# A change to a kernel

A Trainium2 kernel in Tile. Each change is traced through the code before it is run; then its result is given, and at the end why.

## The inputs

From the reference program:

~~~python
D_MODEL = 1024
BATCH = 1
SEQ = 256
DEPTH = 2
GRID_W = 64
CTX_LEN = 256
N_MIXERS = 2
N_A = (DEPTH + 1) // 2
N_B = DEPTH // 2
N_MOD = 9
D_FF = 2816
CONV_DIM = D_MODEL
CONV_W = 3
MLA_HEADS = 8
QK_NOPE = 128
QK_ROPE = 64
QK_HEAD = QK_NOPE + QK_ROPE
V_HEAD = 128
Q_LORA = 256
KV_LORA = 128
ROPE_BASE = 10000.0
QK_SCALE = QK_HEAD ** -0.5
Q_BLOCK = 128
EPS = 1e-6
kernel_name = "hybrid_shortconv_mla_macaron_dit"
_drawn_inputs = setup_inputs
def setup_inputs(seed: int = 0) -> dict:
    key = jax.random.key(seed)
    ks = jax.random.split(key, 24)
    f32 = jnp.float32
    def nrm(k, shape, scale):
        return jax.random.normal(k, shape, f32) * scale
    def gain(k, shape):
        return 1.0 + 0.1 * jax.random.normal(k, shape, f32)
    D = D_MODEL
    return {
        "x": nrm(ks[0], (BATCH, SEQ, D), 1.0),
        "c": nrm(ks[1], (BATCH, D), 1.0),
        "ctx": nrm(ks[2], (BATCH, CTX_LEN, D), 1.0),
        "c_ctx": nrm(ks[3], (D,), 1.0),
        "w_mod": nrm(ks[4], (DEPTH, D, N_MOD * D), 0.5 * D ** -0.5),
        "b_mod": nrm(ks[5], (DEPTH, N_MOD * D), 0.02),
        "g_norm": gain(ks[6], (DEPTH, 3, D)),
        "ffn_w1": nrm(ks[7], (DEPTH, 2, D, D_FF), D ** -0.5),
        "ffn_w3": nrm(ks[8], (DEPTH, 2, D, D_FF), D ** -0.5),
        "ffn_w2": nrm(ks[9], (DEPTH, 2, D_FF, D), D_FF ** -0.5),
        "sc_w_in": nrm(ks[10], (N_A, D, 3 * CONV_DIM), D ** -0.5),
        "sc_conv": nrm(ks[11], (N_A, CONV_W, CONV_DIM), CONV_W ** -0.5),
        "sc_w_out": nrm(ks[12], (N_A, CONV_DIM, D), CONV_DIM ** -0.5),
        "mla_w_a": nrm(ks[13], (N_B, D, Q_LORA + KV_LORA + QK_ROPE), D ** -0.5),
        "mla_g_qa": gain(ks[14], (N_B, Q_LORA)),
        "mla_w_uq": nrm(ks[15], (N_B, Q_LORA, MLA_HEADS * QK_HEAD), Q_LORA ** -0.5),
        "mla_g_kva": gain(ks[16], (N_B, KV_LORA)),
        "mla_w_ukv": nrm(ks[17], (N_B, KV_LORA, MLA_HEADS * (QK_NOPE + V_HEAD)), KV_LORA ** -0.5),
        "mla_g_q": gain(ks[18], (N_B, QK_HEAD)),
        "mla_g_k": gain(ks[19], (N_B, QK_HEAD)),
        "mla_w_o": nrm(ks[20], (N_B, MLA_HEADS * V_HEAD, D), (MLA_HEADS * V_HEAD) ** -0.5),
    }
def setup_inputs(seed=0):
    import zlib
    import numpy as np
    out = dict(_drawn_inputs(seed))
    spreads = {}
    factors = {'ctx': 3.897, 'mla_g_qa': 8.0, 'mla_g_kva': 8.0, 'mla_g_q': 8.0, 'mla_g_k': 8.0}
    for name, (base, spread) in spreads.items():
        noise = np.random.default_rng([zlib.crc32(name.encode()), seed]).standard_normal(out[name].shape)
        drawn = base * np.exp(spread * noise) if base else spread * noise
        out[name] = __import__('jax').numpy.asarray(drawn.astype(out[name].dtype))
    for name, factor in factors.items():
        out[name] = (out[name] * factor).astype(out[name].dtype)
    return out
~~~

## The kernel

This version passes the check below. Parts that the changes do not touch are left out, as marked.

~~~python
from contextlib import ExitStack, contextmanager
import numpy as np
import concourse.bass as bass
import concourse.tile as tile
from concourse import mybir
from concourse._compat import with_exitstack
F32 = mybir.dt.float32
F32R = mybir.dt.float32r
AF = mybir.ActivationFunctionType
ALU = mybir.AluOpType
AX = mybir.AxisListType
P = 128
D = 1024
ND = D // P
NLAT = 256
NCTX = 256
T = NLAT + NCTX
DEPTH = 2
NMOD = 9
DFF = 2816
NF = DFF // P
PARTS = ((0, 7), (7, 14), (14, 22))
GMAX = 8
HEADS = 8
QK_NOPE = 128
QK_ROPE = 64
QK_HEAD = QK_NOPE + QK_ROPE
V_HEAD = 128
Q_LORA = 256
KV_LORA = 128
QK_SCALE = QK_HEAD ** -0.5
KR_N = KV_LORA + QK_ROPE
FIRST_ORDER = """
g0 R0 h00 l00 r0 x0 f0 Y0 h01 l01 R1 Y1 U0 A00
n1 h10 h11 h20 h21 l10 l11 g1 r1 x1 U1 A10 l20 l21 f1 a1 y1 U2 A20 A01
n2 g2 r2 A11 x2 f2 a2 n3 y2 A21 A02 a3 y3
g3 r3 A12 x3 f3 n4 a4 y4 h02 h03 l02 l03 A22 A03 A13 A23 n5 a5 y5 h12 h13 l12 l13 h22 h23 l22 l23 A04
g4 r4 A14 n6 x4 f4 a6 n7 y6 A24 A05 a7 y7 A15 A25 q Z A06 A07 A16 A17 A26 A27
"""
FIRST_MOD = ((0, 1), (1, 1), (2, 2), (4, 2), (6, 2))
MLA_ORDER = """L0 Q01 Q00 Q02 L1 R N0 n0 n1 T1 Q12 T0 Q10 n2 n3 Q11 N1 X1 n4 n5 D0 n6 n7 D1 D2 D3 D4 D5 D6 O0 D7 U K00 L2 L3 K10 T2 T3 V0 X3 K20 K30 O1 V1 V2 V3 H K31 K21 K11 K01"""
FILL = (5, 14, 1, 6, 0)
EPS = 1e-6
GRID_W = 64
ROPE_BASE = 10000.0
LAT = (0, NLAT)
CTX = (NLAT, T)
ALL = (0, T)
V_BMOD = 0
V_GN = V_BMOD + DEPTH * NMOD * ND
V_CONV = V_GN + DEPTH * 3 * ND
V_GQA = V_CONV + 3 * ND
V_GKVA = V_GQA + 2
V_GQN = V_GKVA + 1
V_GKN = V_GQN + 1
V_GQR = V_GKN + 1
V_GKR = V_GQR + 64
V_N = V_GKR + 64
NB = 3
RAWB = 2
MODB = 4
EARLY = ("gh", "gl", None, "gh")
NROW = 16
CP = 32
MOD_US = 8.0
WCOLS = 16 * P
NZ = NLAT + 2
ZCUT = 3
class Kern:
    def __init__(self, ctx, tc, a, out):
        self.ctx, self.tc, self.nc, self.a, self.out = ctx, tc, tc.nc, a, out
        pool = lambda name, bufs=1, **k: ctx.enter_context(tc.tile_pool(name=name, bufs=bufs, **k))
        self.const = pool("const")
        self.big = pool("big")
        self.wp = pool("wp", NB)
        self.rawp = pool("rawp", RAWB)
        self.tmp = pool("tmp", 2)
        self.psum = pool("psum", 8, space=bass.MemoryType.PSUM)
        self.n = 0
    def nm(self, s):
        self.n += 1
        return f"{s}_{self.n}"
    @contextmanager
    def in_order(self):
# ... lines 85 to 90 left out
        for i in traced[at:]:
            if i.engine in prev:
                self.tc.add_manual_dep(
# ... lines 94 to 97 left out
    def mmps(self):
        return self.psum.tile([P, T], F32, tag="mm", name=self.nm("mm"))
    def plan(self):
        a = self.a
        u = []
        def ffn(l, s):
            for i, (f0, f1) in enumerate(PARTS):
                for f in range(f0, f1):
                    u.append((a["w13"][l, s, f], 16 * P))
                for d in range(ND // 2):
                    u.append((a[f"w2_{i}"][l, s, d], 2 * (f1 - f0) * P))
        ffn(0, 0)
        for ch in range(ND):
# ... lines 111 to 130 left out
    def dma_to(self, j):
        while self.dma_pos < min(j, len(self.units)):
            ap, n = self.units[self.dma_pos]
            t = self.rawp.tile([P, WCOLS], F32, tag="raw", name=self.nm("raw"))
            self.nc.sync.dma_start(t[:, :n], ap)
            self.raw[self.dma_pos] = t
            self.dma_pos += 1
    def wslot(self):
        return [self.wp.tile([P, WCOLS], F32R, tag=t, name=self.nm(t)) for t in ("wh", "wl")]
    def conv_unit(self, j, fine=False):
        if j >= len(self.units):
            return
        n = self.units[j][1]
        self.dma_to(j + 1)
        raw = self.raw.pop(j)
        h, l = self.wslot()
        step = n // (4 if fine else 2) // P * P
        for b0 in range(0, n, step):
            b1 = min(b0 + step, n)
            self.nc.scalar.copy(h[:, b0:b1], raw[:, b0:b1])
            self.nc.vector.tensor_tensor(
                l[:, b0:b1], raw[:, b0:b1], h[:, b0:b1].bitcast(F32), ALU.subtract
            )
        self.ready[j] = (h, l)
        if not self.hold:
            self.dma_to(j + 1 + RAWB)
    def take(self):
        i = self.pos
        self.pos += 1
        return (i,) + self.ready.pop(i)
    def done(self, u, fine=False):
        self.conv_unit(u[0] + NB, fine)
    def mm3(self, ps, c, u, b, x, k, start, stop):
        _, wh, wl = u
        xh, xl = x
        o = ps[:, c[0]:c[1]]
        b = slice(b * P, (b + 1) * P)
        mm = self.nc.tensor.matmul
        mm(o, wh[:, b], xh[:, k, c[0]:c[1]], start=start, stop=False)
        mm(o, wl[:, b], xh[:, k, c[0]:c[1]], start=False, stop=False)
        mm(o, wh[:, b], xl[:, k, c[0]:c[1]], start=False, stop=stop)
    def group(self, ps, c, u, b0, x, ks):
        for n, k in enumerate(ks):
            self.mm3(ps, c, u, b0 + k, x, k, n == 0, n == len(ks) - 1)
    def split(self, src, h, l, scale=None):
        if scale is None:
            self.nc.scalar.copy(h, src)
            self.nc.vector.tensor_tensor(l, src, h.bitcast(F32), ALU.subtract)
        else:
            self.nc.scalar.activation(h, src, AF.Copy, scale=scale)
            self.nc.vector.scalar_tensor_tensor(l, src, scale, h.bitcast(F32), ALU.mult, ALU.subtract)
    def mod_setup(self):
        nc = self.nc
        self.mod = self.const.tile([P, DEPTH, NMOD * ND, 2], F32, name="mod")
        self.fin = self.const.tile([P, DEPTH, NMOD * ND, 2], F32, name="fin")
        self.mod_order = []
        for l in range(DEPTH):
            for js in ((0, 1), (2,), (3, 4), (5,), (6, 7), (8,)):
                for c in range(ND):
                    for j in js:
                        self.mod_order.append((l, j, c))
        self.mod_pos = NROW
        self.mod_dma = 0
        self.mod_tiles = {}
        self.credit = 0.0
    def mod_dma_to(self, j):
        while self.mod_dma < min(j, len(self.mod_order)):
            i = self.mod_dma
            if i < 16 and EARLY[i // 4]:
                if i % 4 == 0:
                    self.early = self.big.tile([P, 4, D], F32, tag=EARLY[i // 4], name=self.nm("early"))
                t = self.early[:, i % 4, :]
            else:
                t = self.gp.tile([P, D], F32, tag="wm", name=self.nm("wm"), bufs=MODB)
            self.nc.sync.dma_start(t, self.a["wmod"][i])
            self.mod_tiles[i] = t
            self.mod_dma += 1
    def mod_step(self):
        if self.mod_pos >= len(self.mod_order):
            return
        nc = self.nc
        i = self.mod_pos
        self.mod_pos += 1
        l, j, c = self.mod_order[i]
        m = j * ND + c
        b = self.vec[:, V_BMOD + l * NMOD * ND + m:V_BMOD + l * NMOD * ND + m + 1]
        self.mod_dma_to(i + 1)
        w = self.mod_tiles.pop(i)
        for cond in range(2):
            o = self.mod[:, l, m, cond:cond + 1]
            junk = self.gp.tile([P, D], F32, tag="junk", name=self.nm("junk"), bufs=1)
            ins = nc.vector.tensor_tensor_reduce(
                junk, w, self.crow[:, cond, :], 1.0, 0.0, ALU.mult, ALU.add, o
            )
            self.tc.keep_in_program_order(ins)
        if not self.hold:
            self.mod_dma_to(i + 1 + MODB)
        src, dst = self.mod[:, l, m, :], self.fin[:, l, m, :]
        if j in (1, 4, 7):
            g = V_GN + (l * 3 + j // 3) * ND + c
            nc.vector.tensor_scalar(dst, src, b, 1.0, ALU.add, ALU.add)
            nc.vector.tensor_scalar(dst, dst, self.vec[:, g:g + 1], None, ALU.mult)
        elif j in (2, 8):
            nc.vector.tensor_scalar(dst, src, b, 0.5, ALU.add, ALU.mult)
        else:
            nc.vector.tensor_scalar(dst, src, b, None, ALU.add)
    def mod_rows(self, g):
        nc = self.nc
        c, n = FIRST_MOD[g]
        ws = [self.mod_tiles.pop(i) for i in range(2 * c, 2 * (c + n))]
        pr = self.mmps()
        for k in range(ND):
            for q, w in enumerate(ws):
                nc.tensor.matmul(
                    pr[q * CP:(q + 1) * CP, 0:P], self.cTp[:, k, :], w[:, k * P:(k + 1) * P],
                    start=k == 0, stop=k == ND - 1, tile_position=(0, q * CP))
        self.mrow = pr
    def mod_copy(self, g):
        row = self.gp.tile([P, P], F32, tag="row", name=self.nm("row"), bufs=1)
        m = 2 * CP * FIRST_MOD[g][1]
        self.nc.scalar.copy(row[0:m, :], self.mrow[0:m, 0:P])
        self.mrow = row
    def mod_turn(self, g):
        pc = self.mmps()
        m = 2 * CP * FIRST_MOD[g][1]
        self.nc.tensor.transpose(pc[:, 0:m], self.mrow[0:m, :], self.ident[0:m, 0:m])
        self.mrow = pc
    def mod_fin(self, g):
        nc = self.nc
        c, n = FIRST_MOD[g]
        src = self.mrow[:, 0:2 * CP * n].rearrange("p (c j x) -> p c j x", c=n, j=2)
        for j in (1, 0):
            m = j * ND + c
            v = lambda o: self.vec[:, o:o + n].unsqueeze(2).broadcast_to([P, n, 2])
            dst = self.fin[:, 0, m:m + n, :]
            nc.vector.tensor_tensor(dst, src[:, :, j, 0:2], v(V_BMOD + m), ALU.add)
            if j:
                nc.vector.scalar_tensor_tensor(dst, dst, 1.0, v(V_GN + c), ALU.add, ALU.mult)
    def mod_need(self, l, js):
        need = max(i for i, (a, j, c) in enumerate(self.mod_order) if a == l and j in js)
        while self.mod_pos <= need:
            self.mod_step()
    def f(self, l, j, c, cond):
        return self.fin[:, l, j * ND + c, cond:cond + 1]
    def bg(self, us, quiet=False):
        self.credit += us
        n = 0
        while self.credit >= MOD_US and not quiet and n < 3:
            self.credit -= MOD_US
            self.mod_step()
            n += 1
    def rsqrt(self, ss, n, w, out):
        nc = self.nc
        y = self.tmp.tile([P, T], F32, tag="t0", name=self.nm("ry"))
        m = self.tmp.tile([P, T], F32, tag="t1", name=self.nm("rm"))
        nc.scalar.activation(y[:, :w], ss, AF.Ln, bias=self.eps, scale=1.0 / n)
        nc.scalar.activation(y[:, :w], y[:, :w], AF.Exp, scale=-0.5)
        nc.vector.tensor_scalar(m[:, :w], ss, -0.5 / n, -0.5 * EPS, ALU.mult, ALU.add)
        q = self.tmp.tile([P, T], F32, tag="t2", name=self.nm("rq"), bufs=1)
        nc.vector.tensor_tensor(q[:, :w], y[:, :w], y[:, :w], ALU.mult)
        nc.vector.tensor_tensor(q[:, :w], q[:, :w], m[:, :w], ALU.mult)
        nc.vector.scalar_tensor_tensor(out, q[:, :w], 1.5, y[:, :w], ALU.add, ALU.mult)
    def square_acc(self, d, c):
        nc = self.nc
        sq = self.tmp.tile([P, T], F32, tag="sq", name=self.nm("sq"))
        nc.scalar.activation(sq[:, c[0]:c[1]], self.h[:, d, c[0]:c[1]], AF.Square)
        if d == ND - 1:
            return sq
        if d == 0:
            nc.gpsimd.tensor_copy(self.acc[:, c[0]:c[1]], sq[:, c[0]:c[1]])
        else:
            nc.gpsimd.tensor_tensor(
                self.acc[:, c[0]:c[1]], self.acc[:, c[0]:c[1]], sq[:, c[0]:c[1]], ALU.add
            )
        return sq
    def norm_stats(self, c, sq):
        nc = self.nc
        ss = self.mmps()
        o = ss[:, c[0]:c[1]]
        nc.tensor.matmul(o, self.ones, self.acc[:, c[0]:c[1]], start=True, stop=False)
        nc.tensor.matmul(o, self.ones, sq[:, c[0]:c[1]], start=False, stop=True)
        return ss
    def norm_apply(self, ss, c, l, j0, cond):
        w = c[1] - c[0]
        r = self.tmp.tile([P, T], F32, tag="rstd", name=self.nm("rstd"))
        self.rsqrt(ss[:, c[0]:c[1]], D, w, r[:, :w])
        for k in range(ND):
            self.norm_chunk(r[:, :w], c, l, j0, cond, k)
        return r[:, :w]
    def norm_chunk(self, r, c, l, j0, cond, k, t=None):
        nc = self.nc
        w = c[1] - c[0]
        if t is None:
            t = self.tmp.tile([P, T], F32, tag="t0", name=self.nm("nt"))[:, :w]
            nc.vector.tensor_tensor(t, self.h[:, k, c[0]:c[1]], r, ALU.mult)
        u = self.tmp.tile([P, T], F32, tag="t1", name=self.nm("nu"))[:, :w]
        sh, a = self.f(l, j0, k, cond), self.f(l, j0 + 1, k, cond)
        yh, yl = self.yh[:, k, c[0]:c[1]], self.yl[:, k, c[0]:c[1]]
        nc.scalar.activation(yh, t, AF.Identity, bias=sh, scale=a)
        nc.vector.tensor_scalar(u, t, a, sh, ALU.mult, ALU.add)
        nc.vector.tensor_tensor(yl, u, yh.bitcast(F32), ALU.subtract)
    def new_y(self):
        self.yh = self.big.tile([P, ND, T], F32R, tag="yh", name=self.nm("yh"))
        self.yl = self.big.tile([P, ND, T], F32R, tag="yl", name=self.nm("yl"))
        self.y = (self.yh, self.yl)
    def new_g(self):
        gh = self.big.tile([P, GMAX, T], F32R, tag="gh", name=self.nm("gh"))
        gl = self.big.tile([P, GMAX, T], F32R, tag="gl", name=self.nm("gl"))
        return gh, gl
    def residual(self, ps, d, c, l, j):
        for cond, r in ((0, LAT), (1, CTX)):
            lo, hi = max(c[0], r[0]), min(c[1], r[1])
            if lo < hi:
                hh = self.h[:, d, lo:hi]
                self.nc.vector.scalar_tensor_tensor(
                    hh, ps[:, lo:hi], self.f(l, j, d, cond), hh, ALU.mult, ALU.add
                )
    def out_pair(self, u, x, ks, l, j, nxt, ctx_on):
        nk = len(ks)
        ds = (ND - 2, ND - 1)
        for e, d in enumerate(ds):
            ps = self.mmps()
            self.group(ps, LAT, u, e * nk, x, ks)
            self.residual(ps, d, LAT, l, j)
            sq = self.square_acc(d, LAT)
        self.new_y()
        cps = [self.mmps(), self.mmps()] if ctx_on else []
        steps = [(e, n) for e in range(len(cps)) for n in range(nk)]
        cut = 3 * nk // 4
        for e, n in steps[:cut]:
            self.mm3(cps[e], CTX, u, e * nk + ks[n], x, ks[n], n == 0, n == nk - 1)
        ss = self.norm_stats(LAT, sq)
        for e, n in steps[cut:]:
            self.mm3(cps[e], CTX, u, e * nk + ks[n], x, ks[n], n == 0, n == nk - 1)
        self.tc.keep_in_program_order(
            self.nc.scalar.preload_act_table_set("natural_log_exp_and_others"))
        self.norm_apply(ss, LAT, nxt[0], nxt[1], 0)
        self.pending = None
        if ctx_on:
            for e, d in enumerate(ds):
                self.residual(cps[e], d, CTX, l, j)
                sq2 = self.square_acc(d, CTX)
            self.pending = lambda: self.norm_apply(self.norm_stats(CTX, sq2), CTX, nxt[0], nxt[1], 1)
    def in_first(self, lat, ctx):
        for k in range(ND):
            for f in lat:
                f(k)
            if k == 1 and self.pending is not None:
                self.pending()
                self.pending = None
        for k in range(ND):
            for f in ctx:
                f(k)
    def by_k(self, c, ps, u, b0):
        return lambda k: self.mm3(ps, c, u, b0 + k, self.y, k, k == 0, k == ND - 1)
    def ffn_epi(self, p1, p3, g, f, w):
        nc = self.nc
        gh, gl = g
        s = self.tmp.tile([P, T], F32, tag="t3", name=self.nm("s"))
        nc.scalar.activation(s[:, :w], p1[:, :w], AF.Silu)
        nc.vector.tensor_tensor(s[:, :w], p3[:, :w], s[:, :w], ALU.mult)
        self.split(s[:, :w], gh[:, f, :w], gl[:, f, :w])
    def first_early(self, un, pss, g, l, j0):
        nc = self.nc
        def mms(ks):
            for k in ks:
                for u, pp in zip(un, pss):
                    for p, b in zip(pp, (0, ND)):
                        self.mm3(p, (0, NZ), u, b + k, self.z, k, k == 0, k == ND - 1)
        mms(range(ZCUT))
        ss = self.norm_stats(LAT, self.z_sq)
        self.tc.keep_in_program_order(
            nc.scalar.preload_act_table_set("natural_log_exp_and_others"))
        mms(range(ZCUT, ND))
        self.new_y()
        r = self.norm_apply(ss, LAT, l, j0, 0)
        for f, (p1, p3) in enumerate(pss):
            b = self.tmp.tile([P, 2], F32, tag="zb", name=self.nm("zb"))
            s = self.tmp.tile([P, T], F32, tag="t3", name=self.nm("zs"))[:, :NLAT]
            t = self.tmp.tile([P, T], F32, tag="sq", name=self.nm("zt"))[:, :NLAT]
# ... lines 411 to 417 left out
    def ffn(self, l, s, ctx_on, nxt, start=None, late=False):
        c = ALL if ctx_on else LAT
        w = c[1]
        us = w * 3 * ND / 2.37e3
        jg = 2 if s == 0 else 8
        for part, (f0, f1) in enumerate(PARTS):
            g = self.new_g()
            nf = f1 - f0
            first = 0
            if part == 0:
                first = 3 if start is not None else 2
                un, pss = [], []
                def more(n):
                    for _ in range(n):
                        un.append(self.take())
                        pss.append((self.mmps(), self.mmps()))
# ... lines 434 to 440 left out
                elif start is not None:
                    start(un, pss, more)
                else:
                    self.in_first(mk(LAT), mk(CTX) if ctx_on else [])
                for f, (u, (p1, p3)) in enumerate(zip(un, pss)):
                    if nxt is not None:
# ... lines 447 to 460 left out
            for i in range(ND // 2):
                u = self.take()
                if end and i == 0 and nxt is not None:
                    self.mod_need(*nxt[2])
                if end and late and i >= ND // 2 - 2:
                    for e in range(2):
                        ps = self.mmps()
                        self.group(ps, LAT, u, e * nf, g, ks)
                        self.residual(ps, 2 * i + e, LAT, l, jg)
                        sq = self.square_acc(2 * i + e, LAT)
                    held.append(u)
                    self.late = held, g, ks, jg, sq
                    continue
                if end and i == ND // 2 - 1 and nxt is not None:
                    self.out_pair(u, g, ks, l, jg, nxt, ctx_on)
                    self.done(u, True)
                    continue
                for e in range(2):
# ... lines 479 to 482 left out
                    if end:
                        if nxt is not None:
                            self.square_acc(d, c)
                        else:
                            self.nc.sync.dma_start(self.out[d], self.h[:, d, :NLAT])
                near = end and nxt is not None and i > 0
                self.done(u, near)
                self.bg(2 * us * nf / ND, near)
    def conv_epi(self, pc, pu, pb, z, ch):
        nc = self.nc
        cs = self.tmp.tile([P, T], F32, tag="t3", name=self.nm("cs"))
        cu = self.tmp.tile([P, T], F32, tag="t0", name=self.nm("cu"))
        o = self.tmp.tile([P, T], F32, tag="t1", name=self.nm("co"))
        nc.scalar.copy(cs, pc)
        nc.vector.tensor_tensor(cu, pu, cs, ALU.mult)
        w = lambda i: self.vec[:, V_CONV + i * ND + ch:V_CONV + i * ND + ch + 1]
# ... lines 499 to 510 left out
    def conv(self, l, nxt):
        z = self.new_g()
        for ch in range(ND):
            if ch != 1:
                ucu, ps = self.take(), [self.mmps() for _ in range(2)]
            else:
                ucu, ps = nxt_cu
            ub = self.take()
            ps.append(self.mmps())
            wb = ((ucu, 0), (ucu, ND), (ub, 0))
            if ch == 0:
                self.in_first([self.by_k(LAT, p, *w) for p, w in zip(ps, wb)], [])
                nxt_cu = self.take(), [self.mmps() for _ in range(2)]
                for p, b in zip(nxt_cu[1], (0, ND)):
                    self.group(p, LAT, nxt_cu[0], b, self.y, range(ND))
                self.in_first([], [self.by_k(CTX, p, *w) for p, w in zip(ps, wb)])
            else:
                for p, (u, b) in zip(ps, wb):
                    c = CTX if ch == 1 and u is ucu else ALL
                    self.group(p, c, u, b, self.y, range(ND))
            self.conv_epi(*ps, z, ch)
# ... lines 532 to 536 left out
        for i in range(ND // 2):
# ... lines 538 to 540 left out
            if i == ND // 2 - 1:
                self.out_pair(u, z, list(range(ND)), l, 5, nxt, True)
            else:
                for e in range(2):
                    d = 2 * i + e
                    ps = self.mmps()
                    self.group(ps, ALL, u, e * ND, z, range(ND))
                    self.residual(ps, d, ALL, l, 5)
                    self.square_acc(d, ALL)
                self.bg(10.4, i > 0)
            self.done(u, i > 0)
    def rot(self, src, tt, tabs, out, nh):
        nc = self.nc
        n = nh * QK_ROPE
        z = self.tmp.tile([P, T], F32, tag="t3", name=self.nm("rz"))[:, :n]
        hv = lambda x: x.rearrange("p (h r) -> p h r", h=nh)
        tb = lambda t: t[:, tt:tt + 1, :].broadcast_to([P, nh, QK_ROPE])
        nc.vector.tensor_tensor(hv(out), hv(src), tb(tabs[0]), ALU.mult)
        nc.vector.tensor_tensor(hv(z), hv(src), tb(tabs[1]), ALU.mult)
        v4 = lambda x: x.rearrange("p (g e f) -> p g e f", e=2, f=QK_ROPE // 4)
        for e in range(2):
            o = v4(out)[:, :, e, :]
            nc.gpsimd.tensor_tensor(o, o, v4(z)[:, :, 1 - e, :], ALU.add)
    def tiny_rsqrt(self, ss, n, cols, mp):
        nc = self.nc
        ts = [mp.tile([P, 16], F32, tag=f"r{i}", name=self.nm("r"), bufs=4)[:, :cols] for i in range(4)]
        y, m, q, o = ts
        nc.scalar.activation(y, ss, AF.Ln, bias=self.eps, scale=1.0 / n)
        nc.scalar.activation(y, y, AF.Exp, scale=-0.5)
        nc.vector.tensor_scalar(m, ss, -0.5 / n, -0.5 * EPS, ALU.mult, ALU.add)
        nc.vector.tensor_tensor(q, y, y, ALU.mult)
        nc.vector.tensor_tensor(q, q, m, ALU.mult)
        nc.vector.scalar_tensor_tensor(o, q, 1.5, y, ALU.add, ALU.mult)
        return o
    def sumsq(self, src, nh, w, out, scale=1.0):
        nc = self.nc
        for i in range(nh):
            j = self.tmp.tile([P, T], F32, tag="t2", name=self.nm("sj"), bufs=1)
            nc.scalar.activation(
                j[:, :w], src[:, i * w:(i + 1) * w], AF.Square, scale=scale, accum_out=out[:, i:i + 1]
            )
    def headsq(self, src, nh, out):
        nc = self.nc
        j = self.tmp.tile([P, T], F32, tag="sq", name=self.nm("hq"))
        nc.scalar.activation(j, src, AF.Square)
        nc.vector.tensor_reduce(out, j.rearrange("p (h r) -> p h r", h=nh), AX.X, ALU.add)
    def heads_acc(self, src, nh, out):
        j = self.tmp.tile([P, T], F32, tag="sq", name=self.nm("hq"))
        w = T // nh
        for i in range(nh):
            s = slice(i * w, (i + 1) * w)
            self.nc.scalar.activation(j[:, s], src[:, s], AF.Square, accum_out=out[:, i:i + 1])
    def mla(self, l, nxt, mp):
        nc = self.nc
        v = lambda i: self.vec[:, i:i + 1]
        mm = nc.tensor.matmul
        small = lambda n, tag: mp.tile([P, n], F32, tag=tag, name=self.nm(tag), bufs=4)
        arh = self.big.tile([P, GMAX * T], F32R, tag="gh", name="arh")
        arl = self.big.tile([P, GMAX * T], F32R, tag="gl", name="arl")
# ... lines 600 to 605 left out
        ot = [mp.tile([P, HEADS, NLAT], F32R, tag=f"ot{i}", name=f"ot{i}") for i in range(2)]
        kn = mp.tile([P, 4, HEADS * P], F32, tag="kn", name="kn")
        krr = self.cst[:, P:].rearrange("p (t r) -> p t r", t=4)
        sskr = mp.tile([P, 4], F32, tag="sskr", name="sskr")
        gqk = mp.tile([P, 1], F32, tag="gqk", name="gqk")
# ... lines 611 to 616 left out
        def out_step(d, n):
            if n == 0:
                cps[d] = self.mmps()
            self.mm3(cps[d], CTX, held[(d - d0) // 2], (d % 2) * nk + ks[n], g, ks[n], n == 0, n == nk - 1)
        def out_end(d):
            self.residual(cps[d], d, CTX, l, jg)
            return self.square_acc(d, CTX)
        self.new_y()
        steps = [(d, n) for d in range(d0, ND) for n in range(nk)]
        def fill(n):
            for _ in range(min(n, len(steps))):
                d, i = steps.pop(0)
                out_step(d, i)
                if i == nk - 1:
                    sqs[d] = out_end(d)
                    if d % 2:
                        self.done(held[(d - d0) // 2], d == d0 + 1)
# ... lines 634 to 636 left out
        fill(FILL[0])
        ss = self.norm_stats(LAT, sq)
        fill(FILL[1])
        self.norm_apply(ss, LAT, l, 3, 0)
        ua = self.take()
        pc = [self.mmps() for _ in range(2)]
        def down(u, tt, c0, w, k):
            _, wh, wl = u
            ws = slice(k * w, (k + 1) * w)
            ts = slice(tt * P, (tt + 1) * P)
            o = (pa[tt] if c0 else pc[tt])[:, c0:c0 + w]
            mm(o, self.yh[:, k, ts], wh[:, ws], start=k == 0, stop=False)
            mm(o, self.yh[:, k, ts], wl[:, ws], start=False, stop=False)
            mm(o, self.yl[:, k, ts], wh[:, ws], start=False, stop=k == ND - 1)
# ... lines 651 to 660 left out
        def chain(tt, c0, w, n):
            p = (pa[tt] if c0 else pc[tt])[:, c0:c0 + w]
            st = small(1, "sa")
            self.sumsq(p, 1, w, st, w ** -0.5)
            r = self.tiny_rsqrt(st, 1, 1, mp)
            t = self.tmp.tile([P, T], F32, tag="t0", name=self.nm("ta"))
            nc.vector.tensor_scalar(t[:, 0:w], p, r, None, ALU.mult)
            ct[tt, n] = t
        def chain_t(tt, w, n):
            for i in range(w // P):
                c = i * NLAT + tt * P
                nc.tensor.transpose(
                    (pq if n else pk[-1])[:, c:c + P], ct[tt, n][:, i * P:(i + 1) * P], self.ident)
        def chain_kr(tt):
            kr = pa[tt][:, Q_LORA + KV_LORA:Q_LORA + KR_N]
            self.sumsq(kr, 1, QK_ROPE, sskr[:, tt:tt + 1])
            if tt < 2:
                self.rot(kr, tt, tabs["k"], krr[:, tt, :], 1)
            else:
                nc.vector.tensor_tensor(krr[:, tt, :], kr, gk, ALU.mult)
        def ck_split(tt):
            s = slice((tt - 1) * P, (tt + 1) * P)
            self.split(pk[-1][:, s], ckT[0][:, s], ckT[1][:, s], v(V_GKVA))
# ... lines 684 to 697 left out
        uq = [self.take(), self.take()]
        ss = self.norm_stats(CTX, sqs[ND - 1])
        nc.gpsimd.tensor_scalar(gq, gq, QK_SCALE, None, ALU.mult)
        tabs = {}
# ... lines 702 to 710 left out
        def q_mm(tt, piece):
# ... lines 712 to 722 left out
            if piece == 2:
                self.headsq(ps, HEADS, st[:, 0:8])
            else:
                self.headsq(ps, 4, st[:, 8 + 4 * piece:12 + 4 * piece])
        def q_norm(tt):
# ... lines 728 to 731 left out
            for piece in range(2):
                t = self.tmp.tile([P, T], F32, tag="t1", name=self.nm("tn"))
# ... lines 734 to 739 left out
            t = self.tmp.tile([P, T], F32, tag="t0", name=self.nm("tr"))
# ... lines 741 to 745 left out
        def q_out(tt, src):
            ts = slice(tt * P, (tt + 1) * P)
            for t, dst, h0, g in src:
                tp = self.mmps()
                for i in range(4):
                    nc.tensor.transpose(tp[:, i * P:(i + 1) * P], t[:, i * P:(i + 1) * P], self.ident)
                self.split(
                    tp.rearrange("p (h t) -> p h t", h=4),
                    dst[0][:, h0:h0 + 4, ts], dst[1][:, h0:h0 + 4, ts], g)
        rctx = self.tmp.tile([P, T], F32, tag="rstd", name=self.nm("rstd"))[:, :NCTX]
        def ctx_chunk(k):
            t = self.tmp.tile([P, T], F32, tag="t0", name=self.nm("nt"))[:, :NCTX]
            nc.gpsimd.tensor_tensor(t, self.h[:, k, NLAT:], rctx, ALU.mult)
            u = self.tmp.tile([P, T], F32, tag="t3", name=self.nm("nu"))[:, :NCTX]
            nc.scalar.activation(u, t, AF.Identity, bias=self.f(l, 3, k, 1), scale=self.f(l, 4, k, 1))
            self.split(u, self.yh[:, k, NLAT:], self.yl[:, k, NLAT:])
        def ctx_down(k):
            if k == 0:
                pa.extend(self.mmps() for _ in range(2))
                pk.append(self.mmps())
            for tt in (2, 3):
                down(uk, tt, Q_LORA, KR_N, k)
        def kv_chain(tt):
            chain(tt, Q_LORA, KV_LORA, 0)
            chain_kr(tt)
        def kv_mm(tt, piece):
            ts = slice(tt * P, (tt + 1) * P)
            p = self.mmps()
            _, wh, wl = kv[0]
            s = slice(piece * T, (piece + 1) * T)
            mm(p, ckT[0][:, ts], wh[:, s], start=True, stop=False)
            mm(p, ckT[0][:, ts], wl[:, s], start=False, stop=False)
            mm(p, ckT[1][:, ts], wh[:, s], start=False, stop=True)
            return p
        def v_tile(tt):
            for i in range(2):
                p = kv_mm(tt, 2 + i)
                s = slice(i * T, (i + 1) * T)
                self.split(p, vv[0][:, tt, s], vv[1][:, tt, s])
# ... lines 785 to 798 left out
        kv, src = [], {}
        def step(op, *n):
# ... lines 801 to 814 left out
            elif op == "U":
                self.done(uk)
                kv.append(self.take())
                ts = [self.big.tile([P, ND, T], F32R, tag=tg, name="v" + tg) for tg in ("yh", "yl")]
# ... lines 819 to 834 left out
        def keys(j):
            kts[j] = kt = self.wslot()
            for i in range(3):
                tp = self.mmps()
                for tt in range(4):
                    if i < 2:
                        src = kn[:, tt, (2 * j + i) * P:(2 * j + i + 1) * P]
                    else:
                        src = self.h[:, 2 * tt + j // 2, NLAT + (j % 2) * P:NLAT + (j % 2 + 1) * P]
                    nc.tensor.transpose(tp[:, tt * P:(tt + 1) * P], src, self.ident)
                s = slice(i * T, (i + 1) * T)
                self.split(tp, kt[0][:, s], kt[1][:, s])
        def scores(i):
# ... lines 848 to 854 left out
            S = self.mmps()
# ... lines 856 to 863 left out
            ps[i] = p = self.tmp.tile([P, T], F32, tag=("t0", "t1")[qb], name=self.nm("p"))
# ... lines 865 to 869 left out
        def probs(i):
            hd, qb = i // 2, i % 2
            j, e = hd // 2, hd % 2
            if i % 4 == 0:
                pts[j] = self.wslot()
            p = ps.pop(i)
            tp = self.mmps()
            for t in range(4):
                nc.tensor.transpose(tp[:, t * P:(t + 1) * P], p[:, t * P:(t + 1) * P], self.ident)
            qs = slice(qb * P, (qb + 1) * P)
            pv = [x[:, e * 4 * NLAT:(e + 1) * 4 * NLAT].rearrange("p (k t) -> p k t", k=4) for x in pts[j]]
            self.split(tp.rearrange("p (k t) -> p k t", k=4), pv[0][:, :, qs], pv[1][:, :, qs])
        def values(hd):
            j, e = hd // 2, hd % 2
            pv = [x[:, e * 4 * NLAT:(e + 1) * 4 * NLAT].rearrange("p (k t) -> p k t", k=4) for x in pts[j]]
            o = self.mmps()[:, :NLAT]
            vs = slice(hd * P, (hd + 1) * P)
            for t in range(4):
                mm(o, vv[0][:, t, vs], pv[0][:, t, :], start=t == 0, stop=False)
                mm(o, vv[0][:, t, vs], pv[1][:, t, :], start=False, stop=False)
                mm(o, vv[1][:, t, vs], pv[0][:, t, :], start=False, stop=t == 3)
            self.split(o, ot[0][:, hd, :], ot[1][:, hd, :])
        for op in MLA_ORDER.split():
            step(op[0], *(int(x) for x in op[1:]))
        n = 2 * HEADS
        for i in range(n):
            if i % 4 == 1 and i + 4 < n:
                keys(i // 4 + 1)
            if i + 2 < n:
                scores(i + 2)
            if i % 2 == 0 and i:
                values(i // 2 - 1)
            if i == n - 1:
                u = self.take()
                po = [self.mmps() for _ in range(2)]
                for e, p in enumerate(po):
                    for k in range(4):
                        self.mm3(p, LAT, u, e * ND + k, ot, k, k == 0, False)
            probs(i)
            if i == n - 5:
# ... lines 910 to 914 left out
        z = mp.tile([P, 2, ND, NZ], F32R, tag="kn", name="z")
# ... lines 916 to 918 left out
        for i in range(ND // 2):
            if i:
                u = self.take()
            for e in range(2):
                d = 2 * i + e
                if i:
                    p = self.mmps()
                    self.group(p, LAT, u, e * ND, ot, range(ND))
                else:
                    p = po[e]
                    for k in range(4, ND):
                        self.mm3(p, LAT, u, e * ND + k, ot, k, False, k == ND - 1)
                self.residual(p, d, LAT, l, 5)
                self.split(self.h[:, d, :NLAT], zh[:, d, :NLAT], zl[:, d, :NLAT], self.f(l, ja, d, 0))
                self.z_sq = self.square_acc(d, LAT)
            self.done(u, i > 1)
    def build(self):
        nc, a = self.nc, self.a
        self.plan()
        self.cT = self.const.tile([P, ND, 2], F32, name="cT")
        self.vec = self.const.tile([P, V_N], F32, name="vec")
        self.cst = self.const.tile([P, P + 4 * QK_ROPE], F32, name="cst")
        self.ones = self.const.tile([P, P], F32, name="ones")
        self.eps = self.const.tile([P, 1], F32, name="eps")
        self.acc = self.const.tile([P, T], F32, name="acc")
        self.h = self.big.tile([P, ND, T], F32, tag="h", name="h")
        self.ident = self.cst[:, 0:P]
        self.cos = self.cst[:, P:P + 2 * QK_ROPE].rearrange("p (t r) -> p t r", t=2)
        self.sin = self.cst[:, P + 2 * QK_ROPE:].rearrange("p (t r) -> p t r", t=2)
        nc.gpsimd.memset(self.ones, 1.0)
        nc.gpsimd.memset(self.eps, EPS)
        with self.tc.tile_pool(name="gp", bufs=1) as gp:
# ... lines 951 to 958 left out
            def load(i):
                if i % 2 == 0:
                    self.stage = self.rawp.tile([P, WCOLS], F32, tag="raw", name=self.nm("raw"))
                t = self.stage[:, i % 2 * 8 * P:(i % 2 + 1) * 8 * P].rearrange("p (e n) -> p e n", e=2)
                src = self.units[i % 3][0].rearrange("p (e n) -> p e n", e=2)
                raws[i] = t
                b = slice(i // 3 * 4 * P, (i // 3 + 1) * 4 * P)
                nc.sync.dma_start(t, src[:, :, b])
# ... lines 967 to 978 left out
            self.crow = gp.tile([P, 2, D], F32, name="crow")
            cf = self.crow.rearrange("p a b -> p (a b)")
            nc.sync.dma_start(cf, a["cc"].broadcast_to([P, 2 * D]))
            self.cTp = gp.tile([P, ND, CP], F32, name="cTp")
# ... lines 983 to 985 left out
            for d in range(ND):
                sq = self.tmp.tile([P, T], F32, tag=("sq", "t3", "t0", "t1")[d % 4], name=self.nm("sq"))
                nc.scalar.activation(sq, self.h[:, d, :], AF.Square)
                if d == 0:
                    sq0 = sq
                else:
                    nc.vector.tensor_tensor(self.acc, sq0 if d == 1 else self.acc, sq, ALU.add)
            r = self.tmp.tile([P, T], F32, tag="rstd", name=self.nm("rstd"))
            ry, rm = [self.tmp.tile([P, T], F32, tag=t, name=self.nm("r")) for t in ("t0", "t1")]
            rq = self.tmp.tile([P, T], F32, tag="t2", name=self.nm("rq"), bufs=1)
            nc.scalar.preload_act_table_set("natural_log_exp_and_others")
            halves = [slice(*c) for c in (LAT, CTX)]
            ss = []
            for c in halves:
                ss.append(self.mmps()[:, c])
                nc.tensor.matmul(ss[-1], self.ones, self.acc[:, c], start=True, stop=True)
            for o, c in zip(ss, halves):
                nc.scalar.activation(ry[:, c], o, AF.Ln, bias=self.eps, scale=1.0 / D)
                nc.scalar.activation(ry[:, c], ry[:, c], AF.Exp, scale=-0.5)
            nts = {}
            nts[0] = self.tmp.tile([P, T], F32, tag="t0", name=self.nm("nt"))
            def rstd(i):
                c, o = halves[i], ss[i]
                nc.vector.tensor_scalar(rm[:, c], o, -0.5 / D, -0.5 * EPS, ALU.mult, ALU.add)
                nc.vector.tensor_tensor(rq[:, c], ry[:, c], ry[:, c], ALU.mult)
                nc.vector.tensor_tensor(rq[:, c], rq[:, c], rm[:, c], ALU.mult)
                nc.vector.scalar_tensor_tensor(r[:, c], rq[:, c], 1.5, ry[:, c], ALU.add, ALU.mult)
                nc.vector.tensor_tensor(nts[0][:, c], self.h[:, 0, c], r[:, c], ALU.mult)
            nus = {}
            def nt(k):
                nts[k] = self.tmp.tile([P, T], F32, tag="t0", name=self.nm("nt"))
                nc.vector.tensor_tensor(nts[k], self.h[:, k, :], r, ALU.mult)
            def nu(k):
                u = nus[k] = self.tmp.tile([P, T], F32, tag="t1", name=self.nm("nu"))
                for cond, c in enumerate(halves):
                    nc.scalar.activation(
                        u[:, c], nts[k][:, c], AF.Identity,
                        bias=self.f(0, 0, k, cond), scale=self.f(0, 1, k, cond))
                nc.scalar.copy(self.yh[:, k, :], u)
            def yl(k):
                nc.vector.tensor_tensor(self.yl[:, k, :], nus[k], self.yh[:, k, :].bitcast(F32), ALU.subtract)
            order = FIRST_ORDER.split()
            slots = {}
            def piece(op, j, p):
                if j not in slots:
                    slots[j] = self.ready[j] = tuple(self.wslot())
                h, l = slots[j]
                raw = raws[p // 2 * 3 + j][:, p % 2, :]
                b = p % 2 * ND * P + p // 2 * 4 * P
                b = slice(b, b + 4 * P)
                if op == "h":
                    nc.scalar.copy(h[:, b], raw)
                else:
                    nc.vector.tensor_tensor(l[:, b], raw, h[:, b].bitcast(F32), ALU.subtract)
            def run(ops, un=None, pss=None, more=None):
                for op in ops:
                    k = int(op[1:2] or 0)
                    k2 = int(op[2:3] or 0)
                    o = op[0]
                    if o == "g":
                        self.mod_rows(k)
                    elif o == "r":
                        self.mod_copy(k)
                    elif o == "x":
                        self.mod_turn(k)
                    elif o == "f":
                        self.mod_fin(k)
                    elif o == "R":
                        rstd(k)
                    elif o == "q":
                        nc.scalar.preload_act_table_set("silu_and_others")
                        for i in range(2):
                            nc.scalar.activation(self.crow[:, i], self.crow[:, i], AF.Silu)
                    elif o == "m":
                        self.mod_step()
                    elif o in "hl":
                        piece(o, k, k2)
                    elif o == "n":
                        nt(k)
                    elif o == "a":
                        nu(k)
                    elif o == "y":
                        yl(k)
                    elif o == "Y":
                        c = (LAT, CTX)[k]
                        self.norm_chunk(r[:, halves[k]], c, 0, 0, k, 0, nts[0][:, halves[k]])
                    elif o == "U":
                        more(1)
                    elif o == "A":
                        for c in (LAT, CTX) if k2 == 0 and k == 0 else (ALL,):
                            for p, b in zip(pss[k], (0, ND)):
                                self.mm3(p, c, un[k], b + k2, self.y, k2, k2 == 0 and c != CTX, k2 == ND - 1)
                    elif o == "Z":
                        self.hold = False
            cut = next(i for i, o in enumerate(order) if o[0] == "U")
            run(order[:cut])
            def start(un, pss, more):
                run(order[cut:], un, pss, more)
                first.__exit__(None, None, None)
            self.pending = None
            self.ffn(0, 0, True, (0, 3, (0, (3, 4))), start)
            self.conv(0, (0, 6, (0, (6, 7))))
            self.ffn(0, 1, True, (1, 0, (1, (0, 1))))
            self.ffn(1, 0, True, (1, 3, (1, (3, 4))), late=True)
            self.mod_need(1, (8,))
        with self.tc.tile_pool(name="mp", bufs=1) as mp:
            self.mla(1, (1, 6, (1, (6, 7))), mp)
            self.ffn(1, 1, False, None)
@with_exitstack
def tile_backbone(ctx: ExitStack, tc: tile.TileContext, a: dict, out: bass.AP):
    Kern(ctx, tc, a, out).build()
def _by_rows(l, j, c):
    return l == 0 and j < 2
def _tables():
    nf = QK_ROPE // 4
    t = np.arange(NLAT)
    pos = np.stack([t // GRID_W, t % GRID_W]).astype(np.float32)
    inv = (np.float32(ROPE_BASE) ** (-np.arange(nf, dtype=np.float32) / np.float32(nf))).astype(np.float32)
    cos = np.zeros((NLAT, QK_ROPE), np.float32)
    sin = np.zeros((NLAT, QK_ROPE), np.float32)
    for r in range(QK_ROPE):
        ax, hf, f = r // 32, (r // 16) % 2, r % 16
        ang = (pos[ax] * inv[f]).astype(np.float32)
        cos[:, r] = np.cos(ang)
        sin[:, r] = -np.sin(ang) if hf else np.sin(ang)
    lay = lambda m: m.reshape(2, P, QK_ROPE).transpose(1, 0, 2).reshape(P, 2 * QK_ROPE)
    return np.concatenate([np.eye(P, dtype=np.float32), lay(cos), lay(sin)], axis=1)
def _cols(v):
    return v.reshape(-1, P).T
def layout(x, c, ctx, c_ctx, w_mod, b_mod, g_norm, ffn_w1, ffn_w3, ffn_w2,
           sc_w_in, sc_conv, sc_w_out, mla_w_a, mla_g_qa, mla_w_uq, mla_g_kva,
           mla_w_ukv, mla_g_q, mla_g_k, mla_w_o):
    C = np.ascontiguousarray
    o = {}
    o["hT"] = C(np.concatenate([x[0], ctx[0]], 0).T.reshape(ND, P, T).transpose(1, 0, 2))
    o["cc"] = C(np.concatenate([c[0], c_ctx])[None])
    o["cT"] = C(np.stack([c[0], c_ctx], 1).reshape(ND, P, 2).transpose(1, 0, 2))
    wn = w_mod.reshape(DEPTH, ND, P, NMOD, ND, P).transpose(0, 3, 4, 2, 1, 5)
    wm = w_mod.transpose(0, 2, 1).reshape(DEPTH, NMOD, ND, P, D)
    parts = []
    for l in range(DEPTH):
        for js in ((0, 1), (2,), (3, 4), (5,), (6, 7), (8,)):
            for ch in range(ND):
                for j in js:
                    nat = _by_rows(l, j, ch)
                    parts.append(wn[l, j, ch].reshape(P, D) if nat else wm[l, j, ch])
    o["wmod"] = np.stack(parts)
    w13 = np.stack([ffn_w1, ffn_w3], 2).reshape(DEPTH, 2, 2, ND, P, NF, P)
    o["w13"] = C(w13.transpose(0, 1, 5, 4, 2, 3, 6).reshape(DEPTH, 2, NF, P, 2 * ND * P))
    for i, (f0, f1) in enumerate(PARTS):
        w2 = ffn_w2[:, :, f0 * P:f1 * P].reshape(DEPTH, 2, f1 - f0, P, ND // 2, 2, P)
        o[f"w2_{i}"] = C(w2.transpose(0, 1, 4, 3, 5, 2, 6).reshape(DEPTH, 2, ND // 2, P, -1))
    ci = sc_w_in[0].reshape(ND, P, 3, ND, P)
# ... lines 1139 to 1160 left out
def kernel(**inputs):
# ... lines 1162 to 1165 left out
    args = {
        k: nc.dram_tensor(k, v.shape, mybir.dt.from_np(v.dtype), kind="ExternalInput").ap()
        for k, v in arrays.items()
    }
    out = nc.dram_tensor("out", (ND, P, NLAT), F32, kind="ExternalOutput").ap()
# ... lines 1171 to 1176 left out
~~~

## The check

Each version is built for the chip and then run in the instruction-level simulator with its race detector on. The run must end, and the outputs must be finite and agree with the reference within bounds. A version can fail by a data race, a semaphore race, a deadlock, NaN or inf, wrong values, a read of memory that it has not written, or a refusal by the build. The simulator fills memory that was never written with NaN and refuses most reads of bytes that still belong to an earlier tile. Tile gives a tile its slot at its first write; tiles of one tag take their slots in the order in which the code first writes them, while other ready work may be reordered; a deadlock over slots is found when the kernel is built.

## Change 1, to the kernel above

~~~diff
--- before.py
+++ after.py
@@ -31,9 +31,8 @@
 QK_SCALE = QK_HEAD ** -0.5
 KR_N = KV_LORA + QK_ROPE
 FIRST_ORDER = """
-g0 R0 h00 l00 r0 x0 f0 Y0 h01 l01 R1 Y1 U0 A00
-n1 h10 h11 h20 h21 l10 l11 g1 r1 x1 U1 A10 l20 l21 f1 a1 y1 U2 A20 A01
-n2 g2 r2 A11 x2 f2 a2 n3 y2 A21 A02 a3 y3
+g0 R0 h00 R1 r0 x0 g1 f0 l00 Y0 h01 l01 U0 A00 r1 x1 Y1 A0x f1 n1 a1 y1 h10 h11 l10 l11 U1 A10 h20 h21 l20 l21 U2 A20
+n2 g2 r2 A01 x2 f2 a2 A11 n3 y2 a3 A21 y3 A02
 g3 r3 A12 x3 f3 n4 a4 y4 h02 h03 l02 l03 A22 A03 A13 A23 n5 a5 y5 h12 h13 l12 l13 h22 h23 l22 l23 A04
 g4 r4 A14 n6 x4 f4 a6 n7 y6 A24 A05 a7 y7 A15 A25 q Z A06 A07 A16 A17 A26 A27
 """
@@ -1040,7 +1039,7 @@
             def run(ops, un=None, pss=None, more=None):
                 for op in ops:
                     k = int(op[1:2] or 0)
-                    k2 = int(op[2:3] or 0)
+                    k2 = int(op[2:3].strip("x") or 0)
                     o = op[0]
                     if o == "g":
                         self.mod_rows(k)
@@ -1072,7 +1071,7 @@
                     elif o == "U":
                         more(1)
                     elif o == "A":
-                        for c in (LAT, CTX) if k2 == 0 and k == 0 else (ALL,):
+                        for c in ((CTX,) if op == "A0x" else (LAT,) if k2 == 0 and k == 0 else (ALL,)):
                             for p, b in zip(pss[k], (0, ND)):
                                 self.mm3(p, c, un[k], b + k2, self.y, k2, k2 == 0 and c != CTX, k2 == ND - 1)
                     elif o == "Z":
~~~

### Trace

1. The hunks, in order.
 - `FIRST_ORDER`: the first two rows are merged and reordered, and the third row moves `A01`, `A11`, `A21`, `A02`. This touches the call order of `mod_rows/copy/turn/fin` for groups 0 and 1, `rstd(1)`, the two `Y` chunks, the `h`/`l` pieces, psum tag "mm", and tmp tags "t0" and "t1".
 - `k2`: parsed with `.strip("x")`.
 - `A` branch: `A00` now does LAT only, and `A0x` does CTX only. Touches `pss[0]`, columns 0:256 and 256:512.

2. Parsing. For `A0x`, `op[1:2]` is "0", so k=0. `op[2:3]` is "x", which strips to "", and `int("" or 0)` is 0. For `x0`, `op[1:2]` is "0" and `op[2:3]` is already empty. No other op has an x in third position, so the parse is sound.

3. Does splitting `A00` break accumulation in PSUM? `A00` runs `mm3` on LAT with start = `k2 == 0 and c != CTX`, which is True. `A0x` runs on CTX with start False. The Trainium skill's page "PSUM — Partial Sum Buffer" says a start matmul clears the written bits of the whole 2 KiB bank on the quadrants written, so the CTX columns are clear and the first CTX matmul overwrites. Its second and third matmuls then add. Between the two come `r1 x1 Y1`, none of which writes `pss[0]`. `A01` is on ALL with start False and comes after `A0x`, so it adds in both halves. `A10` and `A20` have their own tiles and start over ALL. This closes.

4. Are the operands of `A` ready? `Y0` writes `yh/yl[:, 0, LAT]` before `A00`. `Y1` writes the CTX half before `A0x`. `a1 y1` precede `A01`, and `a2 y2` precede `A02`. The pieces `h00 l00 h01 l01` precede `U0`; `h10 h11 l10 l11` precede `U1`; the four for unit 2 precede `U2`. The set of `A` ops is unchanged apart from the split. Nothing is read early here.

5. Tmp slots. "t0" has two buffers: `ry`, then `nts[0]`. `n1` is the third and needs `ry` released; `R1`, its last reader, is earlier in the order. "t1" has `rm`, then `Y0`'s u, then `Y1`'s u, which needs `rm` free after `R1`; that too is earlier. No cycle appears.

6. The modulation chain. All four functions pass their tile through one attribute, `self.mrow`. `mod_rows` ends `self.mrow = pr`; `mod_copy` reads it and ends `self.mrow = row`; `mod_turn` ends `self.mrow = pc`; `mod_fin` reads `self.mrow`. The old order was `g0 r0 x0 f0 ... g1 r1 x1 f1`. The new order is `g0 ... r0 x0 g1 f0 ... r1 x1 ... f1`. Can `g1` between `x0` and `f0` replace what `f0` reads?

7. By hand:
 - `g0`: mrow = pr0.
 - `r0`: mrow = row0.
 - `x0`: mrow = pc0, the transpose, all 128 partitions by 64 columns.
 - `g1`: mrow = pr1.
 - `f0`: `src = self.mrow[:, 0:2 * CP * n]` is pr1[:, 0:64], not pc0.
 No copy of pc0 is held elsewhere, and no line restores it. `r1` then copies pr1, so group 1 itself comes out right.

8. What does pr1 hold? `FIRST_MOD[1]` is (1, 1), so `ws` has two tiles and the matmuls write `pr[q * CP:(q + 1) * CP, 0:P]` for q=0 and 1: partitions 0 to 63 only. `mod_fin(0)` takes `[p, c, j, 0:2]` over all 128 partitions, namely columns 32:34 (j=1) and 0:2 (j=0). Partitions 64 to 127 of pr1 are written by nothing. Partitions 0 to 63 hold untransposed group 1 rows, which are wrong as well.

9. Which bank has pr1? Among printed lines the allocations are two `ss`, pr0, pc0, pr1: the fifth of eight buffers, so a fresh bank holding the NaN fill. Some lines of `build` are left out, so an extra allocation cannot be excluded. If the slot were reused, partitions 64 to 127 would still hold an earlier tile's bytes, which is refused too. Tile tracks the access to pr1 and orders `f0` after the `g1` matmuls, so no race replaces this outcome.

10. Weighing. The read in `f0` is certain on every schedule, because the tile choice is fixed when the code is traced. It comes before `Y0`, the first user of `fin`. NaN in `fin` and wrong values would follow, but the unwritten PSUM read is met first. The remaining edits close. The forecast is a failure at `mod_fin(0)` by reading partitions 64 to 127 of a tile never written there.

Verdict before the run: it reads memory that it has not written, or goes out of bounds (chance of passing: 3 in 100).

### Result

The version read memory that it had not written, or went out of bounds.

~~~text
RuntimeError: Attempt to read data for psum tensor mm_33_208 (id: 5) accessed memory that's partially uninitialized
~~~

## Why change 1 failed

Another version passed the same check. Against the failing version:

~~~diff
--- before.py
+++ after.py
@@ -182,6 +182,7 @@
         nc = self.nc
         self.mod = self.const.tile([P, DEPTH, NMOD * ND, 2], F32, name="mod")
         self.fin = self.const.tile([P, DEPTH, NMOD * ND, 2], F32, name="fin")
+        self.mrow = {}
         self.mod_order = []
         for l in range(DEPTH):
             for js in ((0, 1), (2,), (3, 4), (5,), (6, 7), (8,)):
@@ -243,21 +244,21 @@
                 nc.tensor.matmul(
                     pr[q * CP:(q + 1) * CP, 0:P], self.cTp[:, k, :], w[:, k * P:(k + 1) * P],
                     start=k == 0, stop=k == ND - 1, tile_position=(0, q * CP))
-        self.mrow = pr
+        self.mrow[g] = pr
     def mod_copy(self, g):
         row = self.gp.tile([P, P], F32, tag="row", name=self.nm("row"), bufs=1)
         m = 2 * CP * FIRST_MOD[g][1]
-        self.nc.scalar.copy(row[0:m, :], self.mrow[0:m, 0:P])
-        self.mrow = row
+        self.nc.scalar.copy(row[0:m, :], self.mrow[g][0:m, 0:P])
+        self.mrow[g] = row
     def mod_turn(self, g):
         pc = self.mmps()
         m = 2 * CP * FIRST_MOD[g][1]
-        self.nc.tensor.transpose(pc[:, 0:m], self.mrow[0:m, :], self.ident[0:m, 0:m])
-        self.mrow = pc
+        self.nc.tensor.transpose(pc[:, 0:m], self.mrow[g][0:m, :], self.ident[0:m, 0:m])
+        self.mrow[g] = pc
     def mod_fin(self, g):
         nc = self.nc
         c, n = FIRST_MOD[g]
-        src = self.mrow[:, 0:2 * CP * n].rearrange("p (c j x) -> p c j x", c=n, j=2)
+        src = self.mrow.pop(g)[:, 0:2 * CP * n].rearrange("p (c j x) -> p c j x", c=n, j=2)
         for j in (1, 0):
             m = j * ND + c
             v = lambda o: self.vec[:, o:o + n].unsqueeze(2).broadcast_to([P, n, 2])
~~~

The four modulation helpers hand their tile on through one attribute. The new `FIRST_ORDER` runs `g0 ... r0 x0 g1 f0`, so `mod_rows(1)` executes `self.mrow = pr` after `mod_turn(0)` stored `pc` and before `mod_fin(0)` reads `self.mrow[:, 0:2 * CP * n]`. `FIRST_MOD[1]` is `(1, 1)`: two accumulation groups of eight matmuls, each on 32 rows, write partitions 0 to 63 of that tile's first 128 columns. `mod_fin(0)` reads all 128, so 64 to 127 are unwritten: "partially uninitialized". The message does not say which call made `mm_33_208`; it is likely this tile. The rule, that a version can fail by a read of memory that it has not written, comes from the check and the message; the overwritten attribute is in the code.

The original kernel has the same helpers, but its order completes `g0 r0 x0 f0` before `g1`, so one attribute was enough.

The repair cures it: `self.mrow = {}` and the `[g]` indexing keep each group's tile apart, and `self.mrow.pop(g)` gives `mod_fin(0)` its own transpose although `g1` still comes before `f0`.

A chip would be harmed (not run): `fin` for chunk 0 would be built from group 1's untransposed rows on partitions 0 to 63 and leftover PSUM data on the rest. The PSUM skill page says nothing resets PSUM data within a process.

The trace in hindsight. The forecast was right, by the real cause: steps 6 to 8 found the shared `self.mrow`, the tile `f0` picks up, and the 64 written partitions. Recounted, 2 accumulation groups of 32 rows (8 matmuls each) and the columns 32:34 and 0:2 agree with the code.

Step 5: "n1 is the third" is false for tag "t0". The squares with `d % 4 == 2` take "t0" at d = 2 and 6, so `n1` is the fifth tile of that tag in the printed code. It still takes the slot of `ry`, so the conclusion stands.

Step 9 counted banks with parts of `build` left out and allowed for it. The result settles that doubt: the bytes are reported uninitialized, not as an earlier tile's.

To carry over. When a reordering interleaves stages of two groups that pass tiles through one Python attribute, replay the assignments in the new trace order and check which tile each stage reads and which of its partitions were written.
